# A change to a kernel

A Trainium2 kernel in raw Bass. Each change is traced through the code before it is run; then its result is given, and at the end why.

## The inputs

From the reference program:

~~~python
D_MODEL = 1024
BATCH = 1
SEQ = 256
DEPTH = 2
DA_HEADS = 4
DA_HEAD_DIM = 64
DA_WIDTH = DA_HEADS * 2 * DA_HEAD_DIM
CONV_CH = 512
CONV_WIDTH = 31
SB_HEADS = 8
SB_HEAD_DIM = 64
SB_WIDTH = SB_HEADS * SB_HEAD_DIM
N_BRANCH = 3
Q_BLOCK = 128
ROPE_THETA = 10000.0
MAX_POS_OFFSET = 1024
EPS = 1e-6
NEG_INF = -1e30
IN_SIZES = (DA_WIDTH, DA_WIDTH, DA_WIDTH, 2 * CONV_CH, SB_WIDTH, SB_WIDTH, SB_WIDTH, N_BRANCH * D_MODEL)
IN_COLS = sum(IN_SIZES)
IN_SPLITS = tuple(int(v) for v in np.cumsum(IN_SIZES)[:-1])
N_EXPERTS = 64
TOP_K = 8
N_GROUPS = 8
TOPK_GROUPS = 4
EXPERT_FF = 256
SHARED_FF = 256
ROUTED_SCALE = 2.5
EXPERT_BLOCK = 128
CTX_LEN = 256
GRID_W = 64
N_EVEN = (DEPTH + 1) // 2
N_ODD = DEPTH // 2
M_HEADS = 4
M_HEAD_DIM = D_MODEL // M_HEADS
M_WIDTH = M_HEADS * M_HEAD_DIM
M_CHUNK = 128
M_CONV = 3
P_WINDOWS = (2, 4, 8, 16)
P_GROUPS = len(P_WINDOWS)
P_GROUP_DIM = D_MODEL // P_GROUPS
P_WIDTH = P_GROUPS * P_GROUP_DIM
AB_WIDTH = M_WIDTH + P_WIDTH
def setup_inputs(seed=0):
    out = dict(first_inputs(seed))
    for name, value in second_inputs(seed + 1).items():
        if name != "x":
            out[name + "_2"] = value
    return out
def setup_inputs(seed=0):
    import zlib
    import numpy as np
    out = dict(_drawn_inputs(seed))
    spreads = {}
    factors = {'norm_mix_g': 4.078,
     'qn_g': 5.141,
     'kn_g': 6.735,
     'lam_q1': 4.167,
     'lam_k1': 6.063,
     'subln_g': 4.576,
     'b_dw': 5.315,
     'conv_ln_g': 6.273,
     'conv_ln_b': 8.0,
     'b_proj_b': 5.381,
     'g_pre_2': 3.778,
     'g_post_2': 7.163,
     'ab_mnorm_2': 22.421,
     'ab_pool_scale_2': 8.0,
     'c_sink_2': 64.0,
     'lam_q2': 2.858}
    for name, (base, spread) in spreads.items():
        noise = np.random.default_rng([zlib.crc32(name.encode()), seed]).standard_normal(out[name].shape)
        drawn = base * np.exp(spread * noise) if base else spread * noise
        out[name] = __import__('jax').numpy.asarray(drawn.astype(out[name].dtype))
    for name, factor in factors.items():
        out[name] = (out[name] * factor).astype(out[name].dtype)
    return out
~~~

## The kernel

This version passes the check below. Parts that the changes do not touch are left out, as marked.

~~~python
import math
from contextlib import ExitStack
import numpy as np
import concourse.bass as bass
from concourse import mybir
F32 = mybir.dt.float32
I32 = mybir.dt.int32
U32 = mybir.dt.uint32
ALU = mybir.AluOpType
ACT = mybir.ActivationFunctionType
AX = mybir.AxisListType.X
P = 128
D = 1024
# ... lines 14 to 35 left out
HEADS = (slice(0, 64), slice(64, P))
BOTH = (slice(0, SLOTS), slice(SLOTS, P))
# ... lines 38 to 41 left out
def passes():
    out, at = [], {1: FIXED, 2: FIXED + ALONE, 4: NARROW}
    for p, n in enumerate(ORDER):
# ... lines 45 to 49 left out
        out.append([(first + u, slice(u * w, (u + 1) * w)) for u in range(n)])
# ... lines 51 to 55 left out
def make_consts():
    p = np.arange(P)
    cols = []
    at = [0]
    def add(name, a):
# ... lines 61 to 63 left out
        cols.append(a)
# ... lines 65 to 79 left out
    add("eps", np.full((P, 1), EPS))
# ... lines 81 to 84 left out
    before = np.where(p[:, None] < p[None, :], 0.0, NEG)
# ... lines 86 to 119 left out
    return np.ascontiguousarray(np.concatenate(cols, 1))
class Signal:
    def __init__(self, sem, name, table, ps):
        self.sem, self.name, self.table, self.ps, self.n = sem, name, table, ps, 0
# ... lines 124 to 134 left out
    def all(self):
        return self.sem, self.n
class Kit:
    def __init__(self, nc, ctx, I, consts, out):
        self.nc, self.ctx, self.I, self.consts, self.out = nc, ctx, I, consts, out
        self.te, self.ac, self.ve, self.gp, self.sp = nc.tensor, nc.scalar, nc.vector, nc.gpsimd, nc.sync
        self.ev, self.ps = {}, {}
        self.pe = Signal(self.sem("matmul_done"), "pe", self.ev, self.ps)
        self.act = Signal(self.sem("act_done"), "act", self.ev, self.ps)
        self.dve = Signal(self.sem("dve_done"), "dve", self.ev, self.ps)
        self.pool = Signal(self.sem("pool_done"), "pool", self.ev, self.ps)
# ... lines 146 to 151 left out
        self.s_par, self.s_out = self.sem("params_landed"), self.sem("out_written")
# ... lines 153 to 156 left out
        self.items, self.flat = [], {}
# ... lines 158 to 174 left out
class Program:
    def __init__(self, gen):
        self.gen, self.need, self.over = gen, None, False
    def go(self, K):
        if self.over or (self.need is not None and self.need not in K.ev):
            return False
        try:
            while self.need is None or self.need in K.ev:
                self.need = self.gen.send(None if self.need is None else K.ev[self.need])
# ... lines 184 to 186 left out
def run(K, programs, lasting=()):
# ... lines 188 to 208 left out
def meet(K, eng, own, name, wait=True):
    K.ev[("end", name, own.name)] = own.all()
# ... lines 211 to 220 left out
    def __init__(self, K, at=0):
        self.K, self.at = K, at
# ... lines 223 to 232 left out
def memory(K):
    nc, ctx = K.nc, K.ctx
    late = CONST_COLS["band"][0]
    K.cst = K.sb("cst", [P, late + 2048])
    K.cst_place = K.cst[:, late:late + 2048]
    K.ring_t = K.sb("ring", [P, UNITS * UNIT])
    K.x_halves = K.sb("xT", [P, 2, 8, 256])
    K.xT = K.x_halves[:, 1]
    K.hT = K.sb("hT", [P, 4096])
    K.par = K.sb("par", [P, 938])
    K.by_rank = [K.sb("by_rank", [P, EXPERTS])[:, :].bitcast(I32)] * LAYERS
    K.ar = K.sb("ar", [P, AR_COLS])
    K.banks = [ctx.enter_context(nc.psum_tensor(f"ps{i}", [P, 512], F32)) for i in range(8)]
    K.wdw = [K.sb(f"wdw{l}", [P, 124]) for l in range(LAYERS)]
    K.pmisc = K.sb("pmisc", [P, P])
    K.cosT, K.sinT = K.sb("cosT", [P, 256]), K.sb("sinT", [P, 256])
    K.landed = [K.sem(f"ring_landed{i}") for i in range(2 * UNITS)]
    K.mod_kept = [nc.dram_tensor(f"mod_kept{i}", (8, D), F32).ap() for i in range(4)]
    K.s_more = [[K.sem(f"more_landed{l}{i}") for i in range(2)] for l in range(LAYERS)]
    K.more = [[Signal(K.sem(f"more_{n}{l}"), n, K.ev, K.ps) for n in ("pe", "act", "dve")] for l in range(LAYERS)]
    K.h = K.hT[:, 0:2048].rearrange("p (k t) -> p k t", k=8)
    K.merged = K.hT[:, 2048:4096].rearrange("p (k t) -> p k t", k=8)
    K.ident, K.ones = C(K, "ident"), C(K, "ones")
# ... lines 256 to 261 left out
    K.craw = col(24).rearrange("p (c k) -> p c k", c=3)
    K.cact = col(24).rearrange("p (c k) -> p c k", c=3)
    K.bmod = [col(48).rearrange("p (j k) -> p j k", j=6) for _ in range(LAYERS)]
    K.bmod2 = [col(24).rearrange("p (j k) -> p j k", j=3) for _ in range(2)]
    K.gmix, K.gffn, K.gpre, K.gpost = [[col(8) for _ in range(2)] for _ in range(4)]
    K.brow = [col(64) for _ in range(LAYERS)]
    K.bgate, K.sink = col(4), col(16)
    K.mods = [col(48).rearrange("p (c j k) -> p c j k", c=1, j=6) for _ in range(LAYERS)]
    K.mods2 = [col(48).rearrange("p (c j k) -> p c j k", c=2, j=3) for _ in range(2)]
    K.neglam, K.sublnS = [[col(1) for _ in range(LAYERS)] for _ in range(2)]
    K.lams, K.lexp = col(4), col(4)
    K.amix, K.affn = [[col(8) for _ in range(LAYERS)] for _ in range(2)]
    K.sc2, K.gt2 = [[col(16).rearrange("p (s k) -> p s k", s=2) for _ in range(2)] for _ in range(2)]
    K.e_x, K.t_x = [[col(MORE)] * LAYERS for _ in range(2)]
    K.e_int = [col(1).bitcast(I32) for _ in range(LAYERS)]
    K.n_int = [col(1).bitcast(I32) for _ in range(LAYERS)]
    K.ctx_st = col(4)
def C(K, name):
    o, n = CONST_COLS[name]
    return K.cst[:, o:o + n]
def k_major(flat, n, k=8):
    return flat[:, 0:k * n].rearrange("p (k n) -> p k n", k=k)
# ... lines 284 to 303 left out
def ring_plan(K):
    I = K.I
    def cols(key, w, c0, n, units):
        src = w.rearrange("(p k) n -> p k n", k=8)[:, :, c0:c0 + n]
        K.plan(key, units, [(lambda f: k_major(f, n), src)])
    def gate(l, b):
        for q in range(2):
            cols(("in", l, 4 + b, q), I["w_in"][l], (4 + b) * D + q * 512, 512, 2)
    def half(key, w, q):
        src = w.rearrange("(k p) n -> p k n", k=8)[:, 4 * q:4 * q + 4, :]
        K.plan(key, 2, [(lambda f: k_major(f, D, 4), src)])
# ... lines 315 to 317 left out
    def shared(l):
        K.plan(("up", l, EXPERTS), 2, [(lambda f: f[:, 0:UNIT], I["ws1"][l].rearrange("(p k) f -> p (k f)", k=8)),
                                       (lambda f: f[:, UNIT:2 * UNIT], I["ws3"][l].rearrange("(p k) f -> p (k f)", k=8))])
        K.plan(("down", l, EXPERTS), 1, [(lambda f: k_major(f, D, 2), I["ws2"][l].rearrange("(j p) n -> p j n", j=2))])
# ... lines 322 to 346 left out
    def mod(name, l, j):
        for q in range(2):
            cols((name, l, j, q), I["w_mod" if name == "mod" else "w_mod_2"][l], j * D + q * 512, 512, 2)
    for j in (1, 0):
        mod("mod", 0, j)
    for l in range(LAYERS):
        if l == 1:
            mod(*early_parts(l)[0])
        for n, b in enumerate((1, 2, 0, 3)):
            for q in range(2):
                cols(("in", l, b, q), I["w_in"][l], b * D + q * 512, 512, 2)
# ... lines 358 to 370 left out
        cols(("router", l), I["w_router"][l], 0, EXPERTS, 1)
# ... lines 372 to 374 left out
    cols(("gates",), abw, 7 * D, 16, 1)
    rows(("poolw",), I["ab_pool_w_2"][0].rearrange("g c d -> (g c) d"), 8, 1)
    for g in range(4):
        cols(("pin", g), abw, 5 * D + g * 256, 256, 1)
        cols(("pgate", g), abw, 6 * D + g * 256, 256, 1)
    for h in range(4):
        for n, b in (("q", 0), ("k", 1), ("v", 2), ("o", 3), ("z", 4)):
            cols((n, h), abw, b * D + h * 256, 256, 1)
    for j in (1, 0):
        rows(("about", j), I["ab_w_out_2"][0, j * D:(j + 1) * D, :], 8, 4)
    cw = I["c_w_in_2"][0]
    for j in range(4):
        cols(("cq", j), cw, j * 256, 256, 1)
    cols(("ckv",), cw, D, 512, 2)
    cols(("cz",), cw, D + 512, D, 4)
    rows(("cout",), I["c_w_out_2"][0], 8, 4)
    pos, live, base = 0, [], None
    K.loads = []
    def ring(key, pos, units, parts):
# ... lines 394 to 396 left out
        K.flat[key] = K.ring_t[:, pos * UNIT:(pos + units) * UNIT]
        K.loads.append((key, [("used", *x[2]) for x in under], [(dst(K.flat[key]), src) for dst, src in parts]))
        return pos + units
    for key, units, parts, place in K.items:
        if place is None:
            pos, base = ring(key, pos if pos + units <= UNITS else 0, units, parts), None
        elif not isinstance(place[0], str):
            K.flat[key] = place[0]
# ... lines 405 to 409 left out
            ring(key, 2 * ((base + 4) % 5) + place[1], units, parts)
        else:
            ring(key, UNITS - 1, units, parts)
def expert_weights(K, l, e, name, k):
    w = K.I[name][l][bass.ds(e, 1), :, :]
    return w.rearrange("a (p k) f -> p (a k f)", k=k)
def sp_program(K):
    sp, landed = K.sp, K.landed
    sp.dma_start(K.cst[:, 0:FIRST], K.consts[:, 0:FIRST]).then_inc(K.s_first, 16)
    sp.dma_start(K.xin, K.I["x"][0].rearrange("(i p) d -> p i d", p=P)).then_inc(K.s_x, 16)
    sp.dma_start(K.bmod[0], K.I["b_mod"][0].rearrange("(j p k) -> p j k", j=6, k=8)).then_inc(K.s_part, 16)
    sp.dma_start(K.gmix[0], by_feature(K.I["norm_mix_g"][0])).then_inc(K.s_part, 16)
    counts, expert = [0] * len(landed), {}
    for n, (key, under, parts) in enumerate(K.loads):
        if key[0] == "up" and FIXED <= key[2] < EXPERTS:
            sp.wait_ge(*(yield ("ranked", key[1])))
            expert[key[1:]] = sp.value_load(K.by_rank[key[1]][0:1, key[2]:key[2] + 1], min_val=0, max_val=EXPERTS - 1)
        for event in under:
            sp.wait_ge(*(yield event))
        k = n % len(landed)
        for dst, src in parts:
            if key[0] in ("up", "down") and key[2] < EXPERTS:
                src = expert_weights(K, key[1], expert.get(key[1:], key[2]), *src)
            sp.dma_start(dst, src).then_inc(landed[k], 16)
            counts[k] += 16
# ... lines 435 to 443 stand in the diff
    K.posf, K.ang, K.rn, K.wrap = [arena(256) for _ in range(4)]
    K.rt0 = arena(2, 1024)
    K.xin = K.hT[:, 0:2048].rearrange("p (i d) -> p i d", i=2)
    I = K.I
    K.misc, at = [], 0
    K.misc_rows = []
    def row(key, src):
        nonlocal at
        n = src.shape[0]
        K.misc_rows.append((K.rows[at:at + n, 2, 0:src.shape[1]], src))
        K.misc.append((key, at, n))
        at += n
    row("conv", I["ab_conv_2"][0].rearrange("j (c q) -> (j c) q", q=P))
    for l in range(LAYERS):
        for n in ("b_dw", "conv_ln_g", "conv_ln_b", "b_proj_b"):
            row((n, l), I[n][l].rearrange("(c q) -> c q", q=P))
        row(("subln_g", l), I["subln_g"][l].rearrange("(c q) -> c q", q=P))
    row("mnorm", I["ab_mnorm_2"][0].rearrange("(c q) -> c q", q=P))
    row("pscale", I["ab_pool_scale_2"][0].rearrange("(c q) -> c q", q=P))
    for l in range(LAYERS):
        for n in ("qn_g", "kn_g"):
            src = I[n][l].rearrange("(c q) -> c q", c=1)
            K.misc_rows.append((K.rows[at:at + 1, 2, 64:128], src))
            row((n, l), src)
    K.n_rows = at
    K.PM = {k: K.pmisc[:, o:o + n] for k, o, n in K.misc}
def act_params(K):
    ac, I = K.ac, K.I
# ... lines 472 to 475 left out
def pool_params(K):
    I = K.I
    K.gp.wait_ge(*(yield ("ring", "mod", 0, 1, 1)))
    def load(dst, src, slow=False):
        K.gp.dma_start(dst, src, allow_slow_non_contiguous=slow).then_inc(K.s_par, 16)
# ... lines 481 to 503 left out
    K.ev["params",] = (K.s_par, K.n_par)
# ... lines 505 to 508 left out
def pe_mod_rows(K, name, l, j, col, only=None):
    te = K.te
    for q in range(2):
        w = k_major(K.flat[name, l, j, q], 512)
# ... lines 513 to 559 left out
def pe_mod_later(K, l, n0, n1, bank=None):
    for name, q, j in later_parts(l)[n0:n1]:
        col = first_cond(K) if name == "mod" else (lambda kk: K.cact2[:, kk, :])
        yield from pe_mod_rows(K, name, q, j, col, only=bank)
# ... lines 564 to 567 left out
def pool_mods(K, l, n0, n1):
    gp, parts = K.gp, early_parts(l) + later_parts(l)
    for n in range(n0, min(n1, len(parts))):
# ... lines 571 to 578 left out
        K.ev["mod_kept", *key] = (K.s_kept, K.n_kept)
        gp.wait_ge(*K.ev["mod_kept", *key])
        gp.dma_start(col[:, 0:r, :], kept[0:r, :].rearrange("r (p k) -> p r k", k=8)).then_inc(K.s_col, 16)
        K.ev["mod_col", *key] = (K.s_col, K.n_kept)
def dve_mod_sum(K, dst, src, bias, key):
    ve = K.ve
    ve.tensor_reduce(dst, src, AX, ALU.add).then_inc(*K.dve())
    ve.wait_ge(*K.dve.all())
    ve.tensor_tensor(dst, dst, bias, ALU.add).then_inc(*K.dve(*key))
# ... lines 588 to 627 left out
    ac = K.ac
# ... lines 629 to 658 left out
    ac = K.ac
# ... lines 660 to 667 left out
def dve_tables(K):
    ve, own = K.ve, K.dve.all
# ... lines 670 to 680 left out
    ve.tensor_scalar(ang, K.posf, C(K, "inv"), None, ALU.mult).then_inc(*K.dve())
# ... lines 682 to 712 left out
def act_norm_sum(K, tag, c0, n, sq, r, before, table=True):
    ac = K.ac
# ... lines 715 to 717 left out
    for k in range(0, 8, 2):
        for key in before(k):
            ac.wait_ge(*(yield key))
        ac.activation(sq[:, k:k + 2, :], K.xT[:, k:k + 2, :], ACT.Square).then_inc(*K.act("sq", tag, k))
    ac.wait_ge(*(yield ("norm_sum", tag)))
    ac.activation(r, K.ps["norm_sum", tag][:, 0:n], ACT.Ln, bias=C(K, "eps"), scale=1.0 / D).then_inc(*K.act())
    ac.wait_ge(*K.act.all())
    ac.activation(r, r, ACT.Exp, scale=-0.5).then_inc(*K.act("rstd", tag))
def act_norm_shift(K, tag, n, h, shift):
    for k in range(8):
        for s in range(n // 256):
            seg = slice(s * 256, (s + 1) * 256)
            K.ac.wait_ge(*(yield ("normed", tag, k, s)))
            K.ac.activation(h[:, k, seg], h[:, k, seg], ACT.Identity,
                            bias=shift[s][:, k:k + 1]).then_inc(*K.act("h", tag, k, s))
def act_norm(K, tag, c0, n, h, shift, sq, r, before, table=True):
# ... lines 734 to 742 left out
def dve_norm(K, tag, c0, n, h, scale, r):
    ve = K.ve
    assert (c0, n) == (256, 256)
    ve.wait_ge(*(yield ("rstd", tag)))
    for k in range(8):
        for s in range(n // 256):
            seg = slice(s * 256, (s + 1) * 256)
            ve.scalar_tensor_tensor(h[:, k, seg], K.xT[:, k, :], scale[s][:, k:k + 1],
                                    r[:, seg], ALU.mult, ALU.mult).then_inc(*K.dve("normed", tag, k, s))
def dve_scale(K, dst, part, gain):
    K.ve.scalar_tensor_tensor(dst, part, 1.0, gain, ALU.add, ALU.mult).then_inc(*K.dve())
def layer_memory(K):
    arena = Arena(K)
    K.sq8, K.r1 = arena(8, 256), arena(256)
    arena = Arena(K)
    K.qR, K.kR = arena(4, 256), arena(4, 256)
    K.va, K.vc = arena(2, 512), arena(2, 512)
    K.hpad, K.acc = arena(4, 286), arena(4, 256)
    K.qc, K.kc = K.merged[:, 0:4, :], K.merged[:, 4:8, :]
    keep = arena.at
    K.q_raw, K.q_sq, K.q_t1, K.q_r = [[arena(2, 256) for _ in range(2)] for _ in range(4)]
    arena = Arena(K, keep)
    K.oa, K.oc = arena(4, 256), arena(4, 256)
    K.diff = [dict(s=arena(2, 256), a=arena(256), st=arena(8), at=arena(3, P), o=arena(256)) for _ in range(2)]
    K.stick_z, K.stick_e = [[arena(384) for _ in range(2)] for _ in range(2)]
    K.lnm, K.lnr = arena(256), arena(256)
    K.rt1 = [arena(1024) for _ in range(2)]
    K.mcol = [arena(8, 8) for _ in range(6)]
    room = arena(256)
    K.mcol += [room[:, n * 64:(n + 1) * 64].rearrange("p (a b) -> p a b", a=8) for n in range(4)]
    K.cact2 = room.rearrange("p (a b) -> p a b", a=8)
    K.gate_a = K.x_halves[:, 0]
    K.ob = K.hpad[:, :, 0:256]
    arena = Arena(K)
    K.f_y, K.sg = [arena(256) for _ in range(3)], arena(8, 256)
def mix_ready(K, l):
    return (lambda k: ()) if l == 0 else (lambda k: (("res", l - 1, k), ("res", l - 1, k + 1)))
def in_halves(K, l, b):
    return [k_major(K.flat["in", l, b, q], 512) for q in range(2)]
# ... lines 782 to 848 left out
def pe_turning(K, l, it):
# ... lines 850 to 852 left out
    te.matmul(bs[:, :], C(K, "blk64"), K.q_sq[it % 2], start=True, stop=True).then_inc(*K.pe("q_ss", l, it, ps=bs))
    bw = yield from K.bank(("q_sin", l, it))
    te.matmul(bw[:, :], C(K, "swap_half"), K.q_raw[it % 2], start=True, stop=True).then_inc(*K.pe("q_sw", l, it, ps=bw))
def act_projections(K, l):
    ac = K.ac
# ... lines 858 to 884 left out
    for it in range(4):
        gain = K.PM["qn_g" if it < 2 else "kn_g", l]
        ac.wait_ge(*(yield ("q_ps", l, it)))
        ps = K.ps["q_ps", l, it][:, :].rearrange("p (c t) -> p c t", c=2)
# ... lines 889 to 893 left out
        ac.activation(K.q_raw[it % 2], ps, ACT.Copy, scale=gain).then_inc(*K.act("q_raw", l, it))
        ac.activation(K.q_sq[it % 2], ps, ACT.Square).then_inc(*K.act("q_sq", l, it))
# ... lines 896 to 907 left out
def dve_conv(K, l, n0, n1):
    ve = K.ve
    for n in range(n0, n1):
# ... lines 911 to 915 left out
        else:
            ve.wait_ge(*K.ev["conv", l, n - 4])
# ... lines 918 to 921 left out
    ve, own = K.ve, K.dve.all
# ... lines 923 to 965 left out
    gp = K.gp
# ... lines 967 to 976 left out
def pe_diff(K, l, heads, banks):
    te, M, n = K.te, K.diff[heads[0]], 0
    for hd in heads:
        for i in range(2):
            w = (i + 1) * P
            for mp in range(2):
                b = yield from K.bank(("d_s", l, hd, i, mp), only=banks[n % 2])
                n += 1
                rows = slice(mp * 64, mp * 64 + 64)
# ... lines 986 to 1007 left out
def act_diff(K, l, heads):
    ac, M = K.ac, K.diff[heads[0]]
    s, st, at = M["s"], M["st"], M["at"]
    for hd in heads:
        for i in range(2):
# ... lines 1013 to 1015 left out
            for mp in range(2):
                ac.activation(s[:, mp, 0:w], s[:, mp, 0:w], ACT.Exp, bias=st[:, 2 + mp:3 + mp],
                              accum_out=st[:, 4 + mp:5 + mp]).then_inc(*K.act("d_exp", l, hd, i, mp))
# ... lines 1019 to 1025 left out
        ac.activation(M["o"], K.ps["d_pv", l, hd][:, 0:256], ACT.Square).then_inc(*K.act("d_sq", l, hd))
# ... lines 1027 to 1030 left out
        ac.activation(M["a"], K.ps["d_ss", l, hd][:, 0:256], ACT.Ln, bias=C(K, "eps"),
                      scale=1.0 / P).then_inc(*K.act())
        ac.wait_ge(*K.act.all())
        ac.activation(M["a"], M["a"], ACT.Exp, scale=-0.5).then_inc(*K.act("d_rstd", l, hd))
        yield PAUSE
def dve_diff(K, l, heads):
    ve, own, M = K.ve, K.dve.all, K.diff[heads[0]]
    s, st, a = M["s"], M["st"], M["a"]
    mask = C(K, "causal")
# ... lines 1040 to 1069 left out
def pe_stick(K, l, own_bank, banks):
    te, z, e = K.te, K.stick_z, K.stick_e
    for c in range(4):
        for u in range(2):
# ... lines 1074 to 1076 left out
            rows = slice(u * 64, u * 64 + 64)
# ... lines 1078 to 1082 left out
        for u in range(2):
            b = yield from K.bank(("s_log", l, c, u), only=banks[u])
            te.wait_ge(*(yield ("s_l", l, c, u)))
            te.matmul(b[:, 256:384], C(K, "from_s"), e[u][:, 256:384], start=True, stop=True)
            te.matmul(b[:, 0:P], C(K, "from_s"), e[u][:, 0:P], start=True, stop=True)
            products(te, b[:, P:256], [(C(K, "from_s"), e[u][:, P:256]),
# ... lines 1089 to 1099 left out
def act_stick(K, l):
    ac, z, e = K.ac, K.stick_z, K.stick_e
    for c in range(4):
# ... lines 1103 to 1108 left out
        for u in range(2):
            ac.wait_ge(*K.ev["s_abs", l, c, u])
            ac.activation(e[u], e[u], ACT.Exp, scale=-1.0).then_inc(*K.act("s_exp", l, c, u))
        for u in range(2):
            ac.wait_ge(*K.ev["s_exp", l, c, u])
            ac.activation(e[u], e[u], ACT.Ln, bias=K.ones[:, 0:1]).then_inc(*K.act("s_ln", l, c, u))
# ... lines 1115 to 1121 left out
def dve_stick(K, l):
    ve, z, e = K.ve, K.stick_z, K.stick_e
    for c in range(4):
        yield PAUSE
        for u in range(2):
# ... lines 1127 to 1129 left out
            ve.scalar_tensor_tensor(z[u], K.ps["s_qk", l, c, u][:, 0:384], 0.125, C(K, "before"), ALU.mult,
# ... lines 1131 to 1151 left out
def act_conv(K, l):
    ac = K.ac
    yield from pause(9)
    ac.wait_ge(*(yield ("c_sum", l)))
    ac.activation(K.lnm, K.ps["c_sum", l][:, 0:256], ACT.Copy, scale=1.0 / 512).then_inc(*K.act("c_mean", l))
    yield from pause(2)
    ac.wait_ge(*(yield ("c_centred", l)))
    ac.activation(K.ob, K.acc, ACT.Square).then_inc(*K.act("c_sq", l))
    yield from pause(2)
    ac.wait_ge(*(yield ("c_ss", l)))
    ac.activation(K.lnr, K.ps["c_ss", l][:, 0:256], ACT.Ln, bias=C(K, "eps"), scale=1.0 / 512).then_inc(*K.act())
    ac.wait_ge(*K.act.all())
    ac.activation(K.lnr, K.lnr, ACT.Exp, scale=-0.5).then_inc(*K.act("c_rstd", l))
def dve_conv_end(K, l):
    ve = K.ve
# ... lines 1167 to 1227 left out
def pe_merge(K, l):
    te, h = K.te, K.h
    K.ev["end", ("branches", l), "pe"] = K.pe.all()
    ready = (("d_oa", l, 2), ("d_oa", l, 3)), (("c_ob", l, 3),), (("s_oc", l, 3),)
    for br, o in enumerate((K.oa, K.ob, K.oc)):
# ... lines 1233 to 1242 left out
        w = k_major(K.flat["proj", l, br], D, 4)
# ... lines 1244 to 1255 left out
    w = [k_major(K.flat["out", l, q], D, 4) for q in range(2)]
# ... lines 1257 to 1267 left out
def act_merge(K, l):
    ac = K.ac
# ... lines 1270 to 1273 left out
    for c in range(4):
        ac.activation(K.ob[:, c, :], K.acc[:, c, :], ACT.Silu, bias=K.PM["conv_ln_b", l][:, c:c + 1],
                      scale=K.PM["conv_ln_g", l][:, c:c + 1]).then_inc(*K.act("c_ob", l, c))
# ... lines 1277 to 1287 left out
    ve, own, n = K.ve, K.dve.all, 0
# ... lines 1289 to 1319 left out
def pool_merge(K, l):
    K.ev["end", ("branches", l), "pool"] = K.pool.all()
    yield from pool_mods(K, l, len(early_parts(l)) + BESIDE, 16)
def moe_memory(K):
    arena = Arena(K)
    K.mk, K.posm = arena(2, 64), arena(2, 64)
    K.count, K.below = arena(1), arena(P)
    K.tok_w = arena(2, 64, 2)
    K.slot, K.slot_row = arena(PASSES + 1, 2), arena(GATHERED).bitcast(U32)
    K.posm_r, K.tok_w_r, K.count_r, K.order = arena(2, 64), arena(2, 64, 2), arena(1), arena(64)
    K.listed = arena(2, 4)
    keep = arena.at
    K.sc, K.bi, K.rep = arena(2, 64), arena(2, 64), arena(2, 64)
    K.s8, K.gs8, K.rank = arena(16, 8), arena(2, 8), arena(2, 8)
    K.cmp1, K.cmp2 = arena(2, 8, 8), arena(2, 8, 8)
    K.top8, K.den = arena(2, 8), arena(2)
    arena = Arena(K, keep + 1024)
    K.f_s, K.wT = [arena(2, P) for _ in range(2)], [arena(256) for _ in range(2)]
    u_g = arena(512)
    K.u_b, K.g_b, K.o_b, K.t_b = u_g[:, 0:256], u_g[:, 256:512], arena(1024), arena(256)
    K.more_at, K.more_tok_w = arena(2, 2), arena(2, 2, 2)
    K.x_g = arena(1024)
    K.more_one = K.x_g[:, 512:640].rearrange("p (b e) -> p b e", b=2)
    K.more_pick = K.x_g[:, 0:512].rearrange("p (b a n) -> p b a n", b=2, a=2)
    K.wbuf = [[arena(2, 2048), arena(2048)], [arena(2, 2048), K.hT[:, 0:2048]]]
    arena = Arena(K, keep)
    K.x_b = arena(8, P)
    K.gs, K.ss = [K.o_b[:, n:n + 512].rearrange("p (j t) -> p j t", j=2) for n in (0, 512)]
    K.hx = K.hT[:, 2048:4096].rearrange("p (i d) -> p i d", i=2)
    K.y_s = K.hT[:, 0:2048].rearrange("p (i d) -> p i d", i=2)
    K.hx_rows = K.nc.dram_tensor("hx_rows", (256, D), F32).ap()
# ... lines 1351 to 1362 left out
def weights_up(K, l, e):
    return K.flat["up", l, e][:, 0:2 * UNIT].rearrange("p (m k f) -> p m k f", m=2, k=8)
def weights_down(K, l, e, j, q):
    return k_major(K.flat["down", l, e], D, 2)[:, j, q * 512:(q + 1) * 512]
def pe_moe_start(K, l):
    te, h = K.te, K.h
    yield from pe_norm(K, ("ffn", l), 256, K.sq8)
    w = k_major(K.flat["router", l], EXPERTS)
# ... lines 1371 to 1404 left out
    w2 = k_major(K.flat["down", l, EXPERTS], D, 2)
# ... lines 1406 to 1436 left out
def pe_lists_ranked(K, l):
# ... lines 1438 to 1440 left out
    products(te, b[:, 256:320], [(C(K, "row")[0:64, 0:1].to_broadcast([64, P]), perm)])
# ... lines 1442 to 1463 left out
def dve_moe_start(K, l):
# ... lines 1465 to 1478 left out
    tri8 = C(K, "tri8").rearrange("p (a b) -> p a b", a=8)
# ... lines 1480 to 1515 left out
    for i in range(2):
        ve.tensor_scalar(mk[:, i, :], mk[:, i, :], den[:, i:i + 1], 2.5, ALU.mult, ALU.mult).then_inc(*K.dve())
        ve.tensor_copy(K.tok_w[:, i, :, 0], C(K, "token")[:, i:i + 1].to_broadcast([P, 64])).then_inc(*K.dve())
# ... lines 1519 to 1524 left out
    ve.tensor_tensor(K.below, K.ones, C(K, "from_s"), ALU.subtract).then_inc(*K.dve("chosen", l))
# ... lines 1526 to 1533 left out
def dve_ranks(K, l):
    ve, own, ps = K.ve, K.dve.all, K.ps["ranks", l]
    key, mine = K.key_row[0:64, :], K.count_r[0:64, :]
    ve.scalar_tensor_tensor(key, ps[0:64, 192:256], 64.0, C(K, "ahead_row")[0:64, :], ALU.mult,
                            ALU.add).then_inc(*K.dve("counted", l))
    ve.scalar_tensor_tensor(mine, K.count[0:64, :], 64.0, C(K, "ahead")[0:64, :], ALU.mult, ALU.add).then_inc(*K.dve())
# ... lines 1540 to 1544 left out
    ve.tensor_scalar(K.perm[0:64, :], C(K, "iota")[0:64, 0:64], mine, None, ALU.is_equal).then_inc(*K.dve("perm", l))
def dve_ranked(K, l):
# ... lines 1547 to 1552 left out
    for i in range(2):
        ve.tensor_copy(K.tok_w_r[:, i, :, 0], C(K, "token")[:, i:i + 1].to_broadcast([P, 64])).then_inc(*K.dve())
# ... lines 1555 to 1558 left out
def pe_slots(K, l, p, b, at):
# ... lines 1560 to 1562 left out
    for r, cols in PASS[p]:
        for i in range(2):
            ins = te.matmul(b[cols, at:at + 2], s[:, i, cols], tok_w[:, i, r, :], start=(i == 0), stop=(i == 1))
# ... lines 1566 to 1589 left out
def pe_up(K, l, p):
# ... lines 1591 to 1596 left out
    for kk in range(8):
        for r, cols in PASS[p]:
            ins = te.matmul(b[cols, :], K.x_b[:, kk, cols], weights_up(K, l, r)[:, :, kk, :], start=(kk == 0),
# ... lines 1600 to 1615 left out
def pe_down(K, l, p):
# ... lines 1617 to 1619 left out
    for q in range(2):
# ... lines 1621 to 1623 left out
        for j in range(2):
            for r, cols in PASS[p]:
                ins = te.matmul(b[cols, :], K.t_b[:, j * P + cols.start:j * P + cols.stop], weights_down(K, l, r, j, q),
# ... lines 1627 to 1689 left out
def act_ctx(K, p):
    ac, st = K.ac, K.ctx_st
    if p == CTX_AT:
        ac.wait_ge(*(yield ("ring", "ctx")))
        ac.wait_ge(*(yield ("used", "down", 1, K.where[1]["ctx_squares"][1])))
        for i in range(2):
            ac.activation(K.hc[:, 4 * i:4 * i + 4, :], K.ctx_raw[:, i, :].rearrange("p (k t) -> p k t", k=4), ACT.Square,
                          accum_out=st[:, i:i + 1]).then_inc(*K.act("ctx_sq", i))
# ... lines 1698 to 1700 left out
    if p in (CTX_AT + 3, CTX_AT + 4):
        for n in (2 * (p - CTX_AT - 3), 2 * (p - CTX_AT - 3) + 1):
            ac.wait_ge(*(yield ("ctx_turned", n)))
            for k in (2 * n, 2 * n + 1):
                ac.activation(K.hc[:, k, :], K.ps["ctx_turned", n][:, (k % 2) * 256:(k % 2) * 256 + 256], ACT.Identity,
                              bias=K.mods2[0][:, 0, 0, k:k + 1], scale=K.sc2[0][:, 0, k:k + 1]).then_inc(*K.act("ctx_h", k))
def dve_ctx(K, p):
    ve, st = K.ve, K.ctx_st
    if p == CTX_AT + 1:
        ve.wait_ge(*(yield ("ctx_sq", 1)))
        ve.tensor_scalar(st[:, 2:4], st[:, 0:2], 1.0 / D, EPS, ALU.mult, ALU.add).then_inc(*K.dve())
# ... lines 1712 to 1744 left out
def dve_select(K, l, p):
# ... lines 1746 to 1750 left out
    for r, cols in PASS[p]:
        for i in range(2):
            ve.tensor_scalar(s[:, i, cols], C(K, "iota")[:, 0:cols.stop - cols.start], posm[:, i, r:r + 1], None,
# ... lines 1754 to 1763 left out
def weights_turned(K, dve, p, w):
    K.ve.wait_ge(*dve.all())
    K.ve.tensor_scalar(w, C(K, "token_row"), K.slot[:, p, 0:1], K.slot[:, p, 1:2], ALU.is_equal, ALU.mult).then_inc(*dve())
def choose(K, dve, lists, x0, s):
    ve, iota = K.ve, C(K, "iota")[:, 0:SLOTS]
# ... lines 1769 to 1771 left out
    for b in range(2):
        x, n = x0 + b, slice(b * SLOTS, (b + 1) * SLOTS)
        ve.tensor_scalar(one[:, b], iota, e_x[:, x:x + 1], None, ALU.is_equal).then_inc(*dve())
        ve.tensor_copy(K.more_tok_w[:, b, :, 0], C(K, "token")).then_inc(*dve())
# ... lines 1776 to 1787 left out
def dve_listing(K, l):
    ve, own = K.ve, K.dve.all
    nb, t1, se, nrow, over = K.nb, K.t1, K.se, K.nrow[0:MORE, :], K.over[0:MORE, :]
    row = C(K, "row")[0:MORE, :]
    found, first, none, t2 = [K.listed[0:MORE, n, 0:1] for n in range(2)] + [K.listed[0:MORE, n, 1:2] for n in range(2)]
    ve.wait_ge(*own())
    ve.tensor_tensor(K.count_r[0:64, :], K.count_r[0:64, :], C(K, "spare")[0:64, :], ALU.add).then_inc(*K.dve())
# ... lines 1795 to 1820 left out
    ve.tensor_scalar(over, C(K, "iota")[0:MORE, 0:EXPERTS], found, None, ALU.is_equal).then_inc(*K.dve())
# ... lines 1822 to 1887 left out
def pool_experts(K, l):
# ... lines 1889 to 1894 left out
    for p in range(1, GATHERED):
# ... lines 1896 to 1900 left out
        K.ev["gathered", l, p] = (K.s_gather, K.n_gather)
# ... lines 1902 to 1906 left out
def sp_load_more(K, l, x):
    sp = K.sp
    e = sp.value_load(K.e_int[l][x:x + 1, 0:1], min_val=0, max_val=EXPERTS - 1)
    a, b = K.wbuf[x % 2]
    for dst, n, k in ((a[:, 0, :], "w1", 8), (a[:, 1, :], "w3", 8), (b, "w2", 2)):
        src = K.I[n][l][bass.ds(e, 1), :, :].rearrange("a (p k) f -> p (a k f)", k=k)
        sp.dma_start(dst, src).then_inc(K.s_more[l][x % 2], 16)
    return K.s_more[l][x % 2], 48 * (x // 2 + 1)
def more_blocks(K, l):
    for sig in (K.pe, K.act, K.dve):
        K.sp.wait_ge(*sig.all())
    total = K.nc.values_load(K.n_int[l][0:1, 0:1], min_val=0, max_val=MORE)
    def chain(x0):
        with K.nc.If(total > x0):
            for x in (x0, x0 + 2):
# ... lines 1922 to 1924 left out
                for eng in (K.te, K.ac, K.ve, K.gp, K.sp):
# ... lines 1926 to 1933 left out
def pe_beyond(K, l, x, landed):
# ... lines 1935 to 1961 left out
    for q, bank in enumerate((o0, o1)):
        for j in range(2):
            for u in range(2):
                w2 = k_major(K.wbuf[u][1], D, 2)
# ... lines 1966 to 2021 left out
def second_memory(K):
# ... lines 2023 to 2036 left out
    K.dif = [arena(2, 512) for _ in range(2)]
    K.pool_gate = [arena(512) for _ in range(2)]
    arena = Arena(K, keep)
    K.vaug = arena(4, 257)
    K.qT, K.kT = arena(2, 512), arena(2, 512)
    K.oh = K.kT.rearrange("p a t -> p (a t)").rearrange("p (j e) -> p j e", j=4)
    K.zT = K.qT
    K.hs, K.upad = arena(4, 256), arena(2, 258)
    causal, recip = CONST_COLS["causal"][0], CONST_COLS["recip"][0]
    K.dm = [K.ym[:, 7, :].rearrange("p (j t) -> p j t", j=4),
            K.cst[:, causal:causal + 512].rearrange("p (j t) -> p j t", j=4)]
    rows, more = [arena(512) for _ in range(4)], K.cst[:, recip:recip + 768]
    K.Cd = [[(rows[0], 0), (rows[1], 0), (more[:, 0:256], 256), (more[:, 512:640], 384)],
            [(rows[2], 0), (rows[3], 0), (more[:, 640:768], 256), (more[:, 256:512], 256)]]
    K.stt, K.ss8 = arena(4, 4), arena(8)
    arena = Arena(K, after_y)
    K.ab_gain, _, K.h_tok = arena(2, 1024), arena(512), [arena(1024) for _ in range(2)]
    K.ab_add, K.ab_sq = arena(1024), arena(1024)
    K.ab_st = arena(4, 8)
    flat = K.x_halves.rearrange("p s k t -> p (s k t)")
    K.x_tok, K.ctx_tok = [flat[:, n:n + 2048].rearrange("p (i d) -> p i d", i=2) for n in (0, 2048)]
    arena = Arena(K)
    K.aq, K.az, K.ao = arena(8, 256), arena(8, 256), arena(8, 256)
    K.ak, K.av, K.akd = arena(2, 512), arena(4, 256), arena(4, 512)
    K.at1 = [arena(256) for _ in range(2)]
# ... lines 2062 to 2067 stand in the diff
    return a.rearrange("p (s t) -> p s t", s=2)
def dve_scales2(K, l):
    for q in range(2):
        dve_scale(K, K.sc2[l][:, q, :], K.mods2[l][:, q, 1, :], K.gpre[l])
        K.ve.tensor_tensor(K.gt2[l][:, q, :], K.mods2[l][:, q, 2, :], K.gpost[l], ALU.mult).then_inc(*K.dve())
    K.dve.also("scales2", l)
    K.ve.wait_ge(*K.dve.all())
def pe_scan(K):
    te, h = K.te, K.h2
    w = K.flat["gates",][:, 0:128].rearrange("p (k n) -> p k n", k=8)
    b = yield from K.bank(("g16",))
    te.wait_ge(*(yield ("ring", "gates")))
    products(te, b[0:16, :], [(w[:, kk, :], h[:, kk, :]) for kk in range(8)]).then_inc(*K.pe("g16_ps", ps=b))
    K.pe.also("used", "gates")
    yield from pause(2)
    for t in range(4):
        b = yield from K.bank(("gate_rows", t))
        if t == 0:
            te.wait_ge(*(yield ("g16",)))
        te.matmul(b[0:4, :], K.ident[0:16, 4 * t:4 * t + 4], K.g16[0:16, :], start=True,
                  stop=True).then_inc(*K.pe("gate_rows_ps", t, ps=b))
        yield PAUSE
    for d in range(2):
        yield from pause(5)
        b = yield from K.bank(("ecol", d))
# ... lines 2093 to 2098 left out
def act_scan(K):
# ... lines 2100 to 2104 left out
    for t in range(4):
        ac.wait_ge(*(yield ("gate_rows_ps", t)))
        ac.activation(K.gates[0:4, t, :], K.ps["gate_rows_ps", t][0:4, :], ACT.Identity,
                      bias=K.bgate[0:4, t:t + 1]).then_inc(*K.act("gate_rows", t))
        yield PAUSE
    for d in range(2):
# ... lines 2111 to 2115 left out
        ac.activation(e, e, ACT.Exp, scale=-1.0).then_inc(*K.act())
        yield PAUSE
        ac.wait_ge(*K.act.all())
        ac.activation(e, e, ACT.Ln, bias=K.ones[0:4, 0:1]).then_inc(*K.act("log_f", d))
# ... lines 2120 to 2161 left out
def pe_pools(K):
    te, h = K.te, K.h2
    begun = {}
    for name, tag in (("pin", "pool_in"), ("pgate", "pool_gate")):
        w = k_major(K.flat[name, 0], 256)
# ... lines 2167 to 2174 left out
    pw = k_major(K.flat["poolw",], 256)
    for g in range(4):
        w = k_major(K.flat["pin", g], 256)
        for c in range(2):
            if g == 0:
                b, cols = begun["pin", c], slice(256, 512)
            else:
                b, cols = (yield from K.bank(("pool_in", g, c))), slice(0, 512)
            if c == 0 and g > 0:
                te.wait_ge(*(yield ("ring", "pin", g)))
            for kk in range(8):
                if g == 0 and c == 0:
                    te.wait_ge(*(yield ("h", ("second", 0), kk, 0)))
                ins = te.matmul(b[:, cols], w[:, kk, c * P:(c + 1) * P], h[:, kk, cols], start=(kk == 0), stop=(kk == 7))
# ... lines 2189 to 2195 left out
        w = k_major(K.flat["pgate", g], 256)
        for c in range(2):
            if g == 0:
                b, cols = begun["pgate", c], slice(256, 512)
            else:
                b, cols = (yield from K.bank(("pool_gate", g, c))), slice(0, 512)
            if c == 0 and g > 0:
                te.wait_ge(*(yield ("ring", "pgate", g)))
            products(te, b[:, cols], [(w[:, kk, c * P:(c + 1) * P], h[:, kk, cols])
# ... lines 2205 to 2242 left out
def dve_pools(K):
# ... lines 2244 to 2247 left out
    for g in range(4):
        for c in range(2):
# ... lines 2250 to 2263 left out
            recip = C(K, "recip")[:, g * 256:(g + 1) * 256].unsqueeze(1).to_broadcast([P, 2, 256])
# ... lines 2265 to 2314 left out
def pe_project(K, n, hd, c):
    w = k_major(K.flat[n, hd], 256)
# ... lines 2317 to 2323 left out
def pe_outer(K, hd):
    te, h = K.te, K.h2
    w = k_major(K.flat["o", hd], 256)
# ... lines 2327 to 2334 left out
    w = k_major(K.flat["z", hd], 256)
    te.wait_ge(*(yield ("ring", "z", hd)))
    for c in range(2):
        b = yield from K.bank(("z_gate", hd, c), only=6 + c)
        for half in range(2):
            cols = slice(half * 256, half * 256 + 256)
            products(te, b[:, cols], [(w[:, kk, c * P:(c + 1) * P], h[:, kk, cols])
# ... lines 2342 to 2352 left out
def pe_tokens(K):
    for i in range(2):
        for k0 in (0, 4):
            b = yield from K.bank(("x_tok", i, k0), only=4 + 2 * i + k0 // 4)
# ... lines 2357 to 2359 left out
def act_tokens(K):
    K.ac.wait_ge(*(yield ("x_back", 1, 4)))
    for i in range(2):
        for k0 in (0, 4):
            dst = K.x_tok[:, i, :].rearrange("p (d k) -> p k d", k=8)[:, k0:k0 + 4, :]
            K.ac.activation(dst, K.ps["x_back", i, k0][:, :].rearrange("p (k t) -> p k t", k=4),
                            ACT.Copy).then_inc(*K.act("x_tok", i, k0))
def pe_heads(K):
# ... lines 2368 to 2371 left out
    for hd in range(4):
# ... lines 2373 to 2378 left out
        w = k_major(K.flat["v", hd], 256)
# ... lines 2380 to 2421 left out
def act_heads(K):
# ... lines 2423 to 2425 left out
    for hd in range(4):
# ... lines 2427 to 2442 left out
        for d in range(2):
# ... lines 2444 to 2447 left out
            for i, rest in enumerate(taken(d)):
                bias = K.acol[:, i, d, hd:hd + 1]
                ac.activation(decayed(K, d, i, i * P, (i + 1) * P), K.dm[d][:, i, :], ACT.Exp, bias=bias).then_inc(*K.act())
                for r0, r1 in rest:
                    ac.activation(decayed(K, d, i, r0, r1), ps[:, r0:r1], ACT.Exp, bias=bias).then_inc(*K.act())
# ... lines 2453 to 2468 left out
        for j in range(4):
            ac.activation(K.oh[:, j, :], K.hs[:, j, :], ACT.Square,
                          accum_out=K.ss8[:, j:j + 1]).then_inc(*K.act("hs_sq", hd, j))
# ... lines 2472 to 2480 left out
def dve_heads(K):
# ... lines 2482 to 2484 left out
    for hd in range(4):
# ... lines 2486 to 2500 left out
        for d in range(2):
            tri = C(K, "tri_f" if d == 0 else "tri_b").unsqueeze(1).to_broadcast([P, 4, P])
# ... lines 2503 to 2551 left out
def of_about(t):
    c = (2, 3, 0, 1)[t] * P
    return slice(c, c + P)
def pe_about_half(K, t, j):
    y, w = (K.ym, K.yp)[j], k_major(K.flat["about", j], D)
# ... lines 2557 to 2592 left out
def act_about_norm(K, t):
    ac, st = K.ac, K.ab_st[:, t, :]
    for q in range(2):
        ac.wait_ge(*(yield ("ab_ps", t, q)))
        ac.activation(K.ab_sq[:, q * 512:(q + 1) * 512], K.ps["ab_ps", t, q][:, :], ACT.Square,
                      accum_out=st[:, q:q + 1]).then_inc(*K.act("ab_sq", t, q))
    ac.wait_ge(*(yield ("ab_sum", t)))
    ac.activation(st[:, 3:4], st[:, 2:3], ACT.Ln, bias=C(K, "eps"), scale=1.0 / D).then_inc(*K.act())
    ac.wait_ge(*K.act.all())
    ac.activation(st[:, 3:4], st[:, 3:4], ACT.Exp, scale=-0.5).then_inc(*K.act("ab_rstd", t))
def act_next_norm(K, t):
    ac, st = K.ac, K.ab_st[:, t, :]
    for q in range(2):
        ac.wait_ge(*(yield ("ab_new", t, q)))
    ac.wait_ge(*K.act.all())
    ac.activation(K.ab_sq, tokens_of(K, t), ACT.Square, accum_out=st[:, 4:5]).then_inc(*K.act())
    ac.wait_ge(*K.act.all())
    ac.activation(st[:, 5:6], st[:, 4:5], ACT.Ln, bias=C(K, "eps"), scale=1.0 / D).then_inc(*K.act())
    ac.wait_ge(*K.act.all())
    ac.activation(st[:, 5:6], st[:, 5:6], ACT.Exp, scale=-0.5).then_inc(*K.act("next_rstd", t))
def tokens_of(K, t):
    return K.x_tok[:, t, :] if t < 2 else K.ctx_tok[:, t - 2, :]
def act_next_h(K, s):
    for n in (0, 2):
        K.ac.wait_ge(*(yield ("h_turned2", s, n)))
        for k in (2 * n, 2 * n + 1):
            src = K.ps["h_turned2", s, n][:, (k % 2) * 256:(k % 2) * 256 + 256]
            K.ac.activation(K.h2[:, k, s * 256:(s + 1) * 256], src, ACT.Identity, bias=K.mods2[1][:, s, 0, k:k + 1],
                            scale=K.sc2[1][:, s, k:k + 1]).then_inc(*K.act("h", ("second", 1), k, s))
# ... lines 2622 to 2638 left out
def dve_about_norm(K, t):
# ... lines 2640 to 2646 left out
    for q in range(2):
        cols = slice(q * 512, (q + 1) * 512)
        if t > 0:
            ve.wait_ge(*(yield ("ab_new", t - 1, q)))
        ve.scalar_tensor_tensor(K.ab_add[:, cols], K.ps["ab_ps", t, q][:, :], st[:, 3:4], K.ab_gain[:, s, cols], ALU.mult,
# ... lines 2652 to 2667 left out
def pool_about(K):
# ... lines 2669 to 2671 left out
    for n, dst in ((1, K.ab_gain[:, 1, :]), (0, K.ab_gain[:, 0, :]), (2, K.gain.rearrange("p q d -> p (q d)"))):
        gp.dma_start(dst, K.gain_row[n].partition_broadcast(P)).then_inc(K.s_gains[n], 16)
    for t in range(4):
        if t == 2:
            gp.wait_ge(K.s_tok, 16)
        for q in range(2):
            cols = slice(q * 512, (q + 1) * 512)
            x = tokens_of(K, t)[:, cols]
            gp.wait_ge(*(yield ("ab_scaled", t, q)))
            gp.tensor_tensor(x, x, K.ab_add[:, cols], ALU.add).then_inc(*K.pool("ab_new", t, q))
def pe_attention_start(K):
    te, h = K.te, K.h2
    hx = h[:, :, 256:512]
    for n in range(8):
        w = k_major(K.flat["cq", n // 2], 256)
# ... lines 2687 to 2700 left out
    w = k_major(K.flat["ckv",], 512)
# ... lines 2702 to 2716 left out
def pe_swap(K, n):
    b = yield from K.bank(("a_sin", n))
    K.te.wait_ge(*(yield ("aq", n) if n < 8 else ("ak", n - 8)))
    K.te.matmul(b[:, 0:256], C(K, "swap_pair"), turned_pairs(K)[n], start=True, stop=True).then_inc(*K.pe("a_sw", n, ps=b))
# ... lines 2721 to 2744 left out
def dve_attention_start(K):
    ve = K.ve
    for n, dst in enumerate(turned_pairs(K)):
# ... lines 2748 to 2753 left out
        ve.tensor_tensor(t1, K.ps["a_sw", n][:, 0:256], C(K, "ax_sin"), ALU.mult).then_inc(*K.dve("a_sin", n))
# ... lines 2755 to 2757 left out
def pool_attention_start(K):
    K.gp.wait_ge(K.s_late, 16)
    for n, dst in enumerate(turned_pairs(K)):
        K.gp.wait_ge(*(yield ("a_sw", n)))
        K.gp.tensor_tensor(dst, dst, C(K, "ax_cos"), ALU.mult).then_inc(*K.pool("a_cos", n))
def pe_gate_z(K):
    te, hx = K.te, K.h2[:, :, 256:512]
    w = k_major(K.flat["cz",], D)
# ... lines 2766 to 2777 left out
def act_gate_z(K):
    ac = K.ac
    for ch in range(8):
# ... lines 2781 to 2785 left out
        ac.activation(K.at1[ch % 2], ps, ACT.Exp, scale=-1.0).then_inc(*K.act())
# ... lines 2787 to 2802 left out
def pe_half(K, i, own_bank, bk):
    te, M = K.te, K.head[i]
    s, p, cols = M["s"], M["p"], slice(i * P, (i + 1) * P)
    for ch in range(8):
# ... lines 2807 to 2813 left out
        for u in range(2):
            rows = HEADS[u]
            te.matmul(b[u][:, :], K.aq[rows, ch, cols], K.akd[rows, kv, :], start=True,
# ... lines 2817 to 2834 left out
def act_half(K, i):
    ac, M = K.ac, K.head[i]
    s, p, st = M["s"], M["p"], M["st"]
    for ch in range(8):
        yield from pause(3)
        ac.wait_ge(*(yield ("a_max", ch, i)))
        for u in range(2):
            if u == 0 and ch > 0:
                ac.wait_ge(*(yield ("a_turned", ch - 1, i, 1)))
            ac.activation(s[:, u, :], K.ps["a_qk", ch, i, u][:, :], ACT.Exp, bias=st[:, 1, u:u + 1], scale=0.125,
                          accum_out=st[:, 2, u:u + 1]).then_inc(*K.act("a_exp", ch, i, u))
# ... lines 2846 to 2849 left out
        ac.activation(s[:, 1, :], s[:, 1, :], ACT.Copy, scale=st[:, 5, 1:2]).then_inc(*K.act("a_w", ch, i, 1))
# ... lines 2851 to 2859 left out
def dve_half(K, i):
    ve, own, M = K.ve, K.dve.all, K.head[i]
    s, st = M["s"], M["st"]
    band = C(K, "band")[:, i * P:(i + 1) * P]
    far = slice(256 + (1 - i) * P, 256 + (2 - i) * P)
    for ch in range(8):
# ... lines 2866 to 2871 left out
        for u in range(2):
            ve.wait_ge(*K.ev["a_s", ch, i, u])
# ... lines 2874 to 2889 left out
        cols = slice(i * P, (i + 1) * P)
        ve.tensor_tensor(K.ao[:, ch, cols], K.az[:, ch, cols], K.ps["a_pv", ch, i][:, 0:P],
# ... lines 2892 to 2904 left out
                    yield from end
        rounds += 1
        if rounds % 2 == 1:
            yield from step(gates)
    while (yield from step(gates)):
        pass
def pe_attention(K):
    yield from heads_side_by_side(pe_half(K, 0, 4, (0, 1)), pe_half(K, 1, 5, (2, 3)), pe_gate_z(K), pe_output(K, 0, (6, 7)))
    yield from pe_output(K, 1, (0, 1))
def pe_output(K, i, banks):
    w = k_major(K.flat["cout",], D)
    if i == 0:
        K.te.wait_ge(*(yield ("ring", "cout")))
    for q in range(2):
        b = yield from K.bank(("out", i, q), only=banks[q])
        pairs = [(K.ao[:, c, i * P:(i + 1) * P], w[:, c, q * 512:(q + 1) * 512]) for c in range(8)]
        if q == 0:
            K.te.wait_ge(*(yield ("ao", 6, i)))
        products(K.te, b[:, :], pairs[:7], last=False)
        if q == 0:
            K.te.wait_ge(*(yield ("ao", 7, i)))
        products(K.te, b[:, :], pairs[7:], first=False).then_inc(*K.pe("y_ps", i, q, ps=b))
    if i == 1:
        K.pe.also("used", "cout")
def act_output(K, i):
# ... lines 2930 to 2959 stand in the diff
        yield from act_output(K, i)
def dve_attention(K):
    ve = K.ve
    ve.tensor_scalar(K.neg_sink, K.sink, -1.0, None, ALU.mult).then_inc(*K.dve())
    yield from heads_side_by_side(dve_half(K, 0), dve_half(K, 1), dve_gate_z(K), pause(0))
    for i in range(2):
# ... lines 2966 to 2973 stand in the diff
    yield from pe_merge(K, l)
    yield from pe_moe_start(K, l)
    yield from pe_experts(K, l)
    yield from meet(K, K.te, K.pe, ("experts", l))
def act_layer(K, l):
    yield from act_projections(K, l)
    yield from act_branches(K, l)
    yield from act_merge(K, l)
    yield from act_moe_start(K, l)
    yield from act_experts(K, l)
    yield from meet(K, K.ac, K.act, ("experts", l))
def dve_layer(K, l):
    yield from dve_projections(K, l)
    yield from dve_branches(K, l)
    yield from dve_merge(K, l)
    yield from dve_moe_start(K, l)
    yield from dve_experts(K, l)
    yield from meet(K, K.ve, K.dve, ("experts", l))
def pool_layer(K, l):
    yield from pool_projections(K, l)
    yield from pool_branches(K, l)
    yield from pool_merge(K, l)
    yield from pool_experts(K, l)
    yield from meet(K, K.gp, K.pool, ("experts", l))
def pe_second(K):
# ... lines 2999 to 3044 left out
def kernel(**inputs):
# ... lines 3046 to 3056 left out
    out = nc.dram_tensor("out_0", (1, 256, D), F32, kind="ExternalOutput").ap()
# ... lines 3058 to 3060 left out
~~~

## The check

Each version is built for the chip and then run in the instruction-level simulator with its race detector on. The run must end, and the outputs must be finite and agree with the reference within bounds. A version can fail by a data race, a semaphore race, a deadlock, NaN or inf, wrong values, a read of memory that it has not written, or a refusal by the build. The simulator fills memory that was never written with NaN and refuses most reads of bytes that still belong to an earlier tile.

## Change 1, to the kernel above

~~~diff
--- before.py
+++ after.py
@@ -435,9 +435,10 @@
         K.ev[("ring", *key)] = (landed[k], counts[k])
     for i in range(2):
         for q in range(2):
+            cols = slice(q * 512, (q + 1) * 512)
             sp.wait_ge(*(yield ("out", i, q)))
-        sp.dma_start(K.out[0, i * P:(i + 1) * P, :], K.ay[:, i, :]).then_inc(K.s_out, 16)
-    sp.wait_ge(K.s_out, 32)
+            sp.dma_start(K.out[0, i * P:(i + 1) * P, cols], K.ay[:, i, cols]).then_inc(K.s_out, 16)
+    sp.wait_ge(K.s_out, 64)
 def start_memory(K):
     arena = Arena(K, 10360)
     K.rows, K.lamrow, K.posi = arena(3, P), arena(8, 64), arena(256)
@@ -2062,6 +2063,7 @@
     K.head = [dict(s=arena(2, 512), p=arena(2, 4, P), st=arena(8, 2)) for _ in range(2)]
     K.neg_sink = arena(16)
     K.gain, K.an = arena(2, 512), arena(2, 4)
+    K.squares = flat[:, 2048:2560]
     K.gain_row = K.nc.dram_tensor("gain_row", (3, D), F32).ap()
     K.ay = K.hT[:, 0:2048].rearrange("p (i d) -> p i d", i=2)
 def segments(a):
@@ -2930,30 +2932,33 @@
     ac, an = K.ac, K.an[:, i, :]
     for q in range(2):
         ac.wait_ge(*(yield ("y_ps", i, q)))
-        ac.activation(K.ay[:, i, q * 512:(q + 1) * 512], K.ps["y_ps", i, q][:, :], ACT.Square,
-                      accum_out=an[:, q:q + 1]).then_inc(*K.act("y_sq", i, q))
+        if q == 1:
+            ac.wait_ge(*K.ev["y_sq", i, 0])
+        ac.activation(K.squares, K.ps["y_ps", i, q][:, :], ACT.Square, accum_out=an[:, q:q + 1]).then_inc(*K.act("y_sq", i, q))
     ac.wait_ge(*(yield ("y_sum", i)))
-    ac.activation(an[:, 3:4], an[:, 2:3], ACT.Ln, bias=C(K, "eps"), scale=1.0 / D).then_inc(*K.act())
+    ac.wait_ge(*K.act.all())
+    ac.activation(an[:, 3:4], an[:, 1:2], ACT.Ln, bias=an[:, 2:3], scale=1.0 / D).then_inc(*K.act())
     ac.wait_ge(*K.act.all())
     ac.activation(an[:, 3:4], an[:, 3:4], ACT.Exp, scale=-0.5).then_inc(*K.act("y_rstd", i))
 def dve_output(K, i):
     ve, an = K.ve, K.an[:, i, :]
     if i == 0:
         ve.wait_ge(K.s_gains[2], 16)
-    ve.wait_ge(*(yield ("y_sq", i, 1)))
-    ve.tensor_tensor(an[:, 2:3], an[:, 0:1], an[:, 1:2], ALU.add).then_inc(*K.dve("y_sum", i))
+    for q in range(2):
+        ve.wait_ge(*(yield ("y_sq", i, q)))
+        if q == 0:
+            ve.scalar_tensor_tensor(an[:, 2:3], an[:, 0:1], 1.0 / D, C(K, "eps"), ALU.mult,
+                                    ALU.add).then_inc(*K.dve("y_sum", i))
+        ve.tensor_tensor(K.ay[:, i, q * 512:(q + 1) * 512], K.ps["y_ps", i, q][:, :], K.gain[:, q, :],
+                         ALU.mult).then_inc(*K.dve("y", i, q))
+    for q in range(2):
+        ve.wait_ge(*(yield ("ab_new", i, q)))
+    ve.wait_ge(*K.dve.all())
     ve.wait_ge(*(yield ("y_rstd", i)))
     for q in range(2):
-        ve.scalar_tensor_tensor(K.ay[:, i, q * 512:(q + 1) * 512], K.ps["y_ps", i, q][:, :], an[:, 3:4], K.gain[:, q, :],
-                                ALU.mult, ALU.mult).then_inc(*K.dve("y", i, q))
-    y = K.ay[:, i, 512:1024]
-    ve.wait_ge(*(yield ("ab_new", i, 1)))
-    ve.wait_ge(*K.dve.all())
-    ve.tensor_tensor(y, y, K.x_tok[:, i, 512:1024], ALU.add).then_inc(*K.dve("out", i, 1))
-def pool_output(K, i):
-    y = K.ay[:, i, 0:512]
-    K.gp.wait_ge(*(yield ("y", i, 0)))
-    K.gp.tensor_tensor(y, y, K.x_tok[:, i, 0:512], ALU.add).then_inc(*K.pool("out", i, 0))
+        y = K.ay[:, i, q * 512:(q + 1) * 512]
+        ve.scalar_tensor_tensor(y, y, an[:, 3:4], K.x_tok[:, i, q * 512:(q + 1) * 512], ALU.mult,
+                                ALU.add).then_inc(*K.dve("out", i, q))
 def act_attention(K):
     yield from heads_side_by_side(act_half(K, 0), act_half(K, 1), act_gate_z(K), pause(0))
     for i in range(2):
@@ -2966,8 +2971,6 @@
         yield from dve_output(K, i)
 def pool_attention(K):
     yield from pool_gate_z(K)
-    for i in range(2):
-        yield from pool_output(K, i)
 def pe_layer(K, l):
     yield from pe_projections(K, l)
     yield from pe_branches(K, l)
~~~

### Trace

1. The diff, hunk by hunk.
 - SP tail: one store per (i, q) of `K.ay[:, i, cols]`; the last wait on `K.s_out` goes from 32 to 64.
 - `second_memory`: new name `K.squares = flat[:, 2048:2560]`, a view of `x_halves`.
 - `act_output`: squares go to `K.squares`, with a wait on `("y_sq", i, 0)` at q = 1. A `K.act.all()` wait is added, and Ln reads `an[:, 1:2]` with bias `an[:, 2:3]`.
 - `dve_output`: `y_sum` becomes `an0/D + eps` after the first square. `ay` = PSUM times gain for each q, then one in-place multiply-add with `x_tok`. Both `out` events come from DVE.
 - `pool_output` and its two calls are removed.

2. Output stores. The loop issues (0,0), (0,1), (1,0), (1,1), each `.then_inc(K.s_out, 16)`. The total is 64, equal to the final wait, and the wait needs every full count, so no partial completion can satisfy it. Each source is [128, 512] and each destination `K.out[0, i*P:(i+1)*P, cols]` is [128, 512]. The four rectangles cover 256 x 1024 exactly once. Each store follows `yield ("out", i, q)`. Does a later DVE write touch a half being stored? For i = 0, `out(0,1)` writes columns 512:1024 while store (0,0) reads 0:512, and i = 1 uses `ay[:, 1, :]`. All disjoint.

3. `K.squares`. `flat` is bound in the same function as `x_halves` flattened, 2*8*256 = 4096 columns. `x_tok` is 0:2048 and `ctx_tok` is 2048:4096, so `squares` lies on `ctx_tok[:, 0, 0:512]`, clear of the residual `x_tok`. Is anyone still using those context tokens? Writers are the load counted by `s_tok` and Pool's `ab_new` at t = 2. A printed reader is ACT's `act_next_norm`, `ac.activation(K.ab_sq, tokens_of(K, t), ...)`, which is followed by `ac.wait_ge(*K.act.all())` on the same engine. Other readers make the normalised context that is turned into `h2[:, k, 0:256]` by `act_next_h`. The attention keys and values come from `h2` (512 tokens in `akd`), scores from those, `ao` from the scores, and `y_ps` waits for `("ao", 6, i)` and `("ao", 7, i)`. ACT writes `squares` only after `y_ps`, so the chain reaches back past those uses. The bodies that read the tokens on DVE are left out, but their product feeds this chain.

4. Reuse of the scratch by ACT. Square (0,0) writes it; (0,1) waits `K.ev["y_sq", 0, 0]`, which `K.act("y_sq", i, q)` recorded when the first was issued. Between (0,1) and (1,0) stands `ac.wait_ge(*K.act.all())` after `y_sum`. (1,1) waits on `y_sq(1,0)`. No pair of writes is left unordered.

5. The statistic. `an` is `arena(2, 4)`, so each i has columns 0 to 3. Square q = 0 fills column 0, q = 1 fills column 1. DVE waits `y_sq(i, 0)` and writes column 2 = `an0 * (1/D) + eps`. ACT then computes Ln(`an1 * (1/D) + an2`), which is Ln((a0 + a1)/1024 + 1e-6), the same quantity as before. Exp with -0.5 gives the reciprocal root.
 Does ACT read its own column 1 too early? The `y_sum` event now covers only q = 0, so it alone would not do. The added `ac.wait_ge(*K.act.all())` covers `y_sq(i, 1)`. The Trainium skill's page on the Vector engine warns that such a same-engine read goes stale with no semaphore, naming a ScalarE accumulator used as scale; here the wait is present. Column 2 is covered by `y_sum`. The second `all()` covers Ln before Exp.
 A [128,1] SBUF bias with an immediate scale is an ordinary form for the activation.

6. Constant `eps`. DVE now reads `C(K, "eps")` as its second tensor, [P, 1] against [P, 1]. The column was loaded with the constants and was the Ln bias in this same function before. The printed overlays of `cst` take the causal, recip and late columns; `second_memory`'s views do not name `eps`. DVE merely reads it, and with the load complete before `y_sq(i, 0)` and no later write to it, nothing races with it.

7. PSUM. For i = 0 the banks are 6 and 7, for i = 1 they are 0 and 1. DVE's `tensor_tensor` on bank q = 0 follows `y_sq(i, 0)`, so ACT has left bank 6. Meanwhile ACT may square bank 7, a different bank. DVE waits `y_sq(i, 1)` before reading bank 7. For i = 1, the same with 0 and 1, while PE writes its banks before each `y_ps`. Could the PE writes for i = 1 meet DVE reads for i = 0? Banks 0/1 against 6/7, no. The multiply has one PSUM and one SBUF input and writes SBUF in fp32, which the PSUM page permits. How `K.bank` frees a bank is left out; the key `("out", i, q)` still gets an event, and that event now comes later than the PSUM read on the same engine, which `K.dve.all()` covers.

8. `ay` on `hT[:, 0:2048]`. The first write was ACT's Square, after `y_ps(i, q)`; now it is DVE's multiply after `y_sq(i, q)`, which itself follows `y_ps(i, q)`. If `h2` shares `hT`, its last readers are the PE gate products, and `ao(7, 0)` uses `az` made from them. `y_ps(0, 0)` waits for `ao(7, 0)`. So the reads are over. ACT no longer writes `ay`, which removes one writer.

9. In-place finish. `y(i, 0)` and `y(i, 1)` are issued, then `ve.wait_ge(*K.dve.all())` covers both before either is read again. `y_rstd` covers column 3. The result is `(ps * gain) * rstd + x_tok`; previously `(ps * rstd) * gain + x_tok`. Only rounding differs. Output equals the first input exactly, same address and step, not a partial overlap. All SBUF operands start at partition 0, so the differing-quadrant hang does not apply.

10. `x_tok` moved from Pool to DVE for columns 0:512. Who covers the `x_tok` read now? The loop waits `("ab_new", i, 0)` and `("ab_new", i, 1)`, and `pool_about` emits exactly these for t = i. `gain` is covered by `s_gains[2]` at i = 0, and i = 1 follows in DVE order.

11. Deadlock. ACT: square 0, square 1, then waits `y_sum`. DVE: waits `y_sq(i,0)`, emits `y_sum`, emits `y(i,0)`, waits `y_sq(i,1)`, then waits `y_rstd`. ACT's square 1 needs nothing from DVE, and `y_sum` precedes DVE's wait for it. No cycle. PE's `pe_output(K, 1, (0, 1))` does not wait on output 0. SP needs only `out` events, now all from DVE. The removed Pool block carried only the wait on `("y", i, 0)` and the event `("out", i, 0)`, which is replaced. `pool_attention` remains a generator by its `yield from`.

12. Weighing. Arithmetic, counts, banks and same-engine reads all close. The riskiest new access is ACT's Square into `K.squares` over `ctx_tok`, closed by `ac.wait_ge(*(yield ("y_ps", i, q)))` through `ao` and the context keys. Next is Ln's read of `an[:, 1:2]`, closed by the added `K.act.all()` wait. What remains uncertain is an unseen user of that half of `x_halves`. The forecast is that the version passes.

Verdict before the run: it passes the check (chance of passing: 92 in 100).

### Result

The version passed the check. It also gave the right result on a Trainium2 chip.

## Why change 1 passed

A near version failed with a data race:

~~~text
PsumBankConflict: PSUM bank conflict (core 0): DVE READ(ps6) and the earlier Activation READ(ps6) both use PSUM bank 6, partitions 0-31, and nothing orders them: the earlier instruction is Activation instruction #944 and engine DVE is only synchronized with Activation instructions through #943.
Prior Instruction I-23496 : ACT Activation wait:S[matmul_done]>=1017 out=[dt.float32@xT_set+2048:[[4096, 128], [1, 512]], dt.float32@ar_set+15920:[[16339, 128], [1, 1]]] in=[dt.float32@ps6_set:[[512, 128], [1, 512]], 0, 1, 0] func=ActivationFunctionType.Square  update:S[act_done]++1
[cut]
~~~

From that version to this one:

~~~diff
--- before.py
+++ after.py
@@ -2946,9 +2946,8 @@
         ve.wait_ge(K.s_gains[2], 16)
     for q in range(2):
-        if q == 1:
-            ve.wait_ge(*(yield ("y_sq", i, 0)))
+        ve.wait_ge(*(yield ("y_sq", i, q)))
+        if q == 0:
             ve.scalar_tensor_tensor(an[:, 2:3], an[:, 0:1], 1.0 / D, C(K, "eps"), ALU.mult,
                                     ALU.add).then_inc(*K.dve("y_sum", i))
-        ve.wait_ge(*(yield ("y_ps", i, q)))
         ve.tensor_tensor(K.ay[:, i, q * 512:(q + 1) * 512], K.ps["y_ps", i, q][:, :], K.gain[:, q, :],
                          ALU.mult).then_inc(*K.dve("y", i, q))
~~~

The tightest place is the PSUM bank that ACT squares and DVE multiplies. For each `q`, ACT runs `ac.activation(K.squares, K.ps["y_ps", i, q][:, :], ACT.Square, ...)` and DVE reads the same bank in `ve.tensor_tensor(K.ay[...], K.ps["y_ps", i, q][:, :], K.gain[:, q, :], ALU.mult)`. Both only read, yet the Trainium skill's PSUM page says two engines on one bank and quadrant collide, reads against reads included. `ve.wait_ge(*(yield ("y_sq", i, q)))` stands before each multiply, so ACT has finished with that bank.

The near version let DVE multiply after `("y_ps", i, q)` alone, and took `y_sq(i, 0)` only at `q == 1`. Its message names the pair: DVE READ(ps6) against ACT #944, a Square into `xT_set+2048`, with DVE synchronized only through #943. Bank 6 is `banks[0]` of `pe_output(K, 0, (6, 7))`, so this is the multiply of `q` = 0.

The new `K.squares` on the context tokens is ordered through `y_ps`, `ao` and the attention keys. The Ln's read of ACT's own `an[:, 1:2]` is covered by the added `ac.wait_ge(*K.act.all())`, since `y_sum` now follows only the first square.

The trace in hindsight. The forecast was right. Step 7 decided it: the multiply on bank 6 follows `y_sq(i, 0)` and the one on bank 7 follows `y_sq(i, 1)`. It did not say that two reads already collide, which is the rule the near version broke; its last step ranked `K.squares` and the Ln read as riskier. No step that the forecast rests on is false; step 6 slips where it puts the earlier Ln bias "in this same function", since that Ln stood in `act_output` on ACT and the new read of `eps` stands in `dve_output` on DVE. Step 3 relied in part on left-out DVE bodies, step 7 on the left-out `K.bank`, and step 8 on an assumed place for `h2`. The pass found no fault in any of these in the simulator, and the chip run gave the right result; step 12's doubt about an unseen user of that half of `x_halves` is settled to that extent.

To carry over. When a change lets a second engine read a PSUM bank earlier, check that it waits for the other engine's read of that bank, not just for the matmul that filled it. When a cross-engine event is moved earlier, check what now covers a same-engine read it used to cover.
